# A change to a kernel

A Trainium2 kernel in raw Bass. Each change is traced through the code before it is run; then its result is given, and at the end why.

## The inputs

From the reference program:

~~~python
D_MODEL = 1024
BATCH = 1
SEQ = 256
DEPTH = 2
CTX_LEN = 256
GRID_W = 64
HEAD_DIM = 64
AXIS_DIM = HEAD_DIM // 2
ATTN_WIDTH = D_MODEL // 2
N_Q_HEADS = ATTN_WIDTH // HEAD_DIM
N_KV_HEADS = N_Q_HEADS // 4
KV_WIDTH = N_KV_HEADS * HEAD_DIM
FOURIER_WIDTH = D_MODEL // 4
FOURIER_GROUP = 64
N_FOURIER_GROUPS = FOURIER_WIDTH // FOURIER_GROUP
GMLP_WIDTH = D_MODEL // 4
GMLP_HEAD = 64
N_GMLP_HEADS = GMLP_WIDTH // GMLP_HEAD
CHUNK = 128
Q_BLOCK = 128
MIX_WIDTH = ATTN_WIDTH + FOURIER_WIDTH + GMLP_WIDTH
IN_WIDTH = ATTN_WIDTH + 2 * KV_WIDTH + FOURIER_WIDTH + 2 * GMLP_WIDTH
SPLITS = [ATTN_WIDTH, ATTN_WIDTH + KV_WIDTH, ATTN_WIDTH + 2 * KV_WIDTH,
          ATTN_WIDTH + 2 * KV_WIDTH + FOURIER_WIDTH,
          ATTN_WIDTH + 2 * KV_WIDTH + FOURIER_WIDTH + GMLP_WIDTH]
D_FF = 4 * D_MODEL
ROPE_THETA = 10000.0
EPS = 1e-6
MOBA_HEADS = 4
DIFF_HEADS = 4
DSA_HEADS = 4
DIFF_V_DIM = 2 * HEAD_DIM
IDX_HEADS = 8
IDX_DIM = 64
MOBA_BLOCK = 256
MOBA_TOPK = 3
def setup_inputs(seed=0):
    out = dict(first_inputs(seed))
    for name, value in second_inputs(seed + 1).items():
        if name != "x":
            out[name + "_2"] = value
    return out
def setup_inputs(seed=0):
    import zlib
    import numpy as np
    out = dict(_drawn_inputs(seed))
    spreads = {}
    factors = {'norm1_g': 5.821,
     'norm2_g': 3.144,
     'q_norm_g': 8.0,
     'k_norm_g': 8.0,
     'gmlp_v_g': 8.0,
     'b_spatial': 8.0,
     'q_norm_g_2': 11.096,
     'k_norm_g_2': 10.555,
     'diff_lambda_2': 3.998,
     'diff_subln_g_2': 8.0,
     'ffn_norm_g_2': 7.93}
    for name, (base, spread) in spreads.items():
        noise = np.random.default_rng([zlib.crc32(name.encode()), seed]).standard_normal(out[name].shape)
        drawn = base * np.exp(spread * noise) if base else spread * noise
        out[name] = __import__('jax').numpy.asarray(drawn.astype(out[name].dtype))
    for name, factor in factors.items():
        out[name] = (out[name] * factor).astype(out[name].dtype)
    return out
~~~

## The kernel

This version passes the check below. Parts that the changes do not touch are left out, as marked.

~~~python
from contextlib import ExitStack
import numpy as np
import concourse.bass as bass
# ... lines 4 to 9 stand in the diff
P = 128
D = 1024
KT = D // P
NT = 256
TT = NT // P
DH = 64
EPS = 1e-6
# ... lines 17 to 20 left out
BODY = 4
CW = 256
# ... lines 23 to 30 left out
CONSTS = dict(ident=P, dft_n=TT * 2 * NT, dft_c=P, dft_s=P, cos1=TT * DH, sin1=TT * DH, cos2=TT * DH, sin2=TT * DH,
              mask=NT, sel=2)
def constant_table():
    t = {k: np.zeros((P, w), np.float32) for k, w in CONSTS.items()}
    t["ident"][:] = np.eye(P)
# ... lines 36 to 41 left out
    norm = 1.0 / np.sqrt(NT * DH)
    t["dft_c"][:] = np.kron(np.eye(2), np.cos(ang)) * norm
    t["dft_s"][:] = np.kron(np.eye(2), -np.sin(ang)) * norm
# ... lines 45 to 56 left out
class Tally:
# ... lines 58 to 63 left out
    def static(self, name):
        return self.n.get(name, 0)
    def add(self, name, k=1):
        self.n[name] = self.n.get(name, 0) + k
    def begin(self, it, step):
        self.it, self.step, self.last = it, step, dict(self.n)
    def end(self, times):
        for name, v in list(self.n.items()):
            d = v - self.last.get(name, 0)
            assert d == self.step.get(name, 0), (name, d, self.step.get(name, 0))
            self.n[name] = v + d * (times - 1)
        self.it, self.step = None, {}
def run_chunks(eng, n, count, per_chunk, body, tail=0, least=1):
    m = count - tail
    head = (m - 1) % BODY + 1
    while head < min(least, m):
        head += BODY
    times = (m - head) // BODY
    for j in range(head):
        body(j, j)
    if times == 1:
        for j in range(head, m):
            body(j, j)
    elif times > 1:
        with eng.Fori(0, times) as it:
            n.begin(it, {k: v * BODY for k, v in per_chunk.items()})
            for j in range(BODY):
                body(head + j, it * BODY + (head + j))
            n.end(times)
    for j in range(m, count):
        body(j, j)
def build(nc, A, consts, out, debug=None):
    top = ExitStack()
    with top:
        def sb(name, shape, dt=F32, stack=top):
            return stack.enter_context(nc.sbuf_tensor(name, shape, dt))
        def sem(name):
            return top.enter_context(nc.semaphore(name))
        residual = sb("residual", [P, KT, 2 * NT])
        act_hi = sb("act_hi", [P, KT, NT], F32R)
        act_lo = sb("act_lo", [P, KT, NT], F32R)
# ... lines 105 to 108 left out
        cols, at = {}, 0
        for name, w in CONSTS.items():
            cols[name] = const[:, at:at + w]
            at += w
        ident, sel, mask = cols["ident"], cols["sel"], cols["mask"]
# ... lines 114 to 120 stand in the diff
        mod = sb("mod", [P, 48, 2])
        mscale = sb("mscale", [P, 2, KT, 2])
        norm_g = sb("norm_g", [P, 2, KT])
        gains1 = sb("gains1", [P, 2 * DH + 256])
        w_sp = sb("w_sp", [P, 4, P])
        b_sp = sb("b_sp", [P, 4])
        norm2_g = sb("norm2_g", [P, 2, KT])
# ... lines 128 to 135 stand in the diff
        best = sb("best", [P, 8])
        with ExitStack() as s:
            wide = sb("wide", [P, KT, NT], stack=s)
            rows_in = sb("rows_in", [P, 2 * TT, D], stack=s)
            cond_raw = sb("cond_raw", [P, 4, KT, 2], stack=s)
            mod_rows = sb("mod_rows", [5, 6 * D], stack=s)
        with ExitStack() as s:
            proj1 = sb("proj1", [P, TT, IN1], stack=s)
            q_t = sb("q_t", [P, NQ1 // 2, NT], stack=s)
            kdup = sb("kdup", [P, TT, 2 * NKV1, DH], stack=s)
            probs1 = sb("probs1", [P, 4, 2 * NT], stack=s)
            probs_t1 = sb("probs_t1", [P, 2, 2 * TT, P], stack=s)
            four = sb("four", [P, 2, 2 * NT], stack=s)
            w_sp_t = sb("w_sp_t", [P, 4, P], stack=s)
            gates = sb("gates", [P, TT, 512], stack=s)
            gtmp = sb("gtmp", [P, TT, 512], stack=s)
            tmp1 = [sb(f"tmp1{i}", [P, 512], stack=s) for i in range(3)]
        with ExitStack() as s:
# ... lines 154 to 160 stand in the diff
        probs_t2 = scratch[:, 1, 0:512].rearrange("p (s k n) -> p s k n", s=2, k=TT)
        relu_t = scratch[:, 1, 512:1024].rearrange("p (s n) -> p s n", s=2)
        diff_rows = scratch[:, 2, :].rearrange("p (t n) -> p t n", t=TT)
        score = scratch[:, 2, 0:NT]
        with ExitStack() as s:
            hid_hi = sb("hid_hi", [P, FF1 // P, NT], F32R, stack=s)
            hid_lo = sb("hid_lo", [P, FF1 // P, NT], F32R, stack=s)
            fa = sb("fa", [P, 2, 2 * NT], stack=s)
            fb = sb("fb", [P, 2, 2 * NT], stack=s)
        bank = [top.enter_context(nc.psum_tensor(f"bank{i}", [P, 512], F32)) for i in range(8)]
# ... lines 171 to 174 left out
        drained_act = sem("drained_act")
        squared = sem("squared")
        relued = sem("relued")
        gate_exp = sem("gate_exp")
        gated = sem("gated")
        gate_hi = sem("gate_hi")
        hidden = sem("hidden")
# ... lines 182 to 187 stand in the diff
        norm_hi = sem("norm_hi")
        norm_lo = sem("norm_lo")
        consts_in = sem("consts_in")
# ... lines 191 to 227 left out
        act_order = sem("act_order")
        dve_order = sem("dve_order")
        block = top.enter_context(nc.Block())
        A_ = A
        TOTAL = [0]
        def program(ph):
            ph.load()
            ph.params(0)
            for l in range(DEPTH):
                ph.ada(l)
                ph.modulation(l)
                for s in (1, 0):
# ... lines 240 to 243 left out
                    else:
                        ph.up("rows1", IN1 // CW, dict(w=A_["w_in"], l=l, base=0))
# ... lines 246 to 251 left out
                    ph.down("mix", D // P // 2, dict(w=A_["w_out"], l=l), s, 16)
                    if debug == ("wout", l, s): return ph.finish()
                    ph.norm(s, 1, 1)
                    ph.up("relu2", FF1 // CW, dict(w=A_["w_mlp1"], l=l, base=0))
                    ph.down("hidden", FF1 // P // 2, dict(w=A_["w_mlp2"], l=l), s, 40)
                    if debug == ("layer", l, s): return ph.finish()
                if l + 1 < DEPTH:
                    ph.params(l + 1)
            for l in range(DEPTH):
                ph.params2(l)
                ph.norm(0, 2, 0)
                ph.up("rows2", -(-IN2 // CW), dict(w=A_["w_in_2"], l=l, base=0))
# ... lines 264 to 266 left out
                ph.down("mix", D // P // 2, dict(w=A_["w_out_2"], l=l), 0, None)
                ph.norm(0, 2, 1)
                ph.up("silu", FF2 // P, dict(w=A_["w_gate_2"], w2=A_["w_up_2"], l=l, base=0))
                ph.down("hidden", FF2 // P // 2, dict(w=A_["w_down_2"], l=l), 0, None, last=l == DEPTH - 1)
                if debug == ("layer2", l, 0): return ph.finish()
            ph.finish()
        PER_CHUNK = {}
        def tiles(ap, k):
            return ap.rearrange("p (k n) -> p k n", k=k)
# ... lines 276 to 281 stand in the diff
            def params(self, l): self.n.add("params", 1)
            params2 = params
            def ada(self, l): self.chunks("ada", 24)
            def up(self, kind, count, w): self.chunks(kind, count)
            def down(self, kind, count, w, s, gate, last=False):
                self.chunks("down", count)
                self.n.add("residual", KT)
            def chunks(self, kind, count):
                self.n.add("chunks", count)
                if kind in ("rows1", "rows2", "ada"):
                    self.n.add("drained_act", count)
                if kind == "relu2":
                    self.n.add("drained_act", count)
                    self.n.add("hidden", count)
                if kind == "silu":
                    self.n.add("gated", count)
                    self.n.add("hidden", count)
            def modulation(self, l): self.n.add("mod", 1)
            def norm(self, s, b, which):
                self.n.add("norm", 1)
# ... lines 302 to 306 left out
            def attend1(self, s):
                self.n.add("scores", 16)
# ... lines 309 to 323 left out
            def attend2(self, l):
                self.n.add("scores", 32)
# ... lines 326 to 328 left out
            def finish(self): pass
        def items1(s):
            keys = TT if s == 1 else 2 * TT
            out = []
            for h in range(NQ1):
                kv, half = h // (NQ1 // NKV1), DH * (h % 2)
                for qt in range(TT):
                    q = q_t[half:half + DH, h // 2, qt * P:(qt + 1) * P]
                    k = k_t[half:half + DH, kv, 0:keys * P]
                    v = [v_rows[:, i, kv * DH:(kv + 1) * DH] for i in range(keys)]
                    o = bank[6 + h // 4][half:half + DH, (h // 2 % 2) * NT + qt * P:(h // 2 % 2) * NT + (qt + 1) * P]
                    out.append(dict(scores=[(q, k, None)], keys=keys, v=v, o=o,
                                    done=(6 + h // 4, 2 * (h // 4)) if h % 4 == 3 and qt == TT - 1 else None))
            return out
        PAIR = dict(mq=0, mk=2, dq=4, dk=8, sq=12, sk=14, iq=16, ik=20)
        def pair(name, h, lo, hi):
            half = DH * (h % 2)
            return pairs_t[half:half + DH, PAIR[name] + h // 2, lo:hi]
        def causal(qt):
            return mask[:, P:2 * P] if qt == 0 else mask[:, :]
        def items2():
            out = []
            for h in range(4):
                for qt in range(TT):
# ... lines 353 to 359 stand in the diff
                for qt in range(TT):
                    n = (qt + 1) * P
                    half = DH * (h % 2)
                    o = bank[7][half:half + DH, h // 2 * NT + qt * P:h // 2 * NT + (qt + 1) * P]
                    out.append(dict(scores=[(pair("sq", h, qt * P, n), pair("sk", h, 0, n), seen[:, qt, 0:n])],
                                    keys=qt + 1, o=o, done=(7, 6) if h == 3 and qt == TT - 1 else None,
                                    v=[proj2[:, i, SV + h * DH:SV + (h + 1) * DH] for i in range(qt + 1)]))
            for qt in range(TT):
# ... lines 368 to 374 stand in the diff
            return out
        class Sync(Phases):
            def load(self):
# ... lines 378 to 381 left out
            def chunk_loads(self, count, pieces, tail=0):
                e, n = self.e, self.n
                base = n.static("chunks")
                def body(j, at):
                    slot = (base + j) % RAW
                    if n.static("chunks") >= RAW:
                        e.wait_ge(lo_ready, n("halves", -2 * (RAW - 1)))
                    for dst, src in pieces(slot, j, at):
                        e.dma_start(dst, src).then_inc(raw_loaded[slot], 16)
                    n.add("chunks", 1)
                    n.add("halves", 2)
                run_chunks(e, n, count, dict(chunks=1, halves=2), body, tail)
            def kslices(self, w, l, base, width):
                src = w[l].rearrange("(k p) n -> p k n", p=P)
                def pieces(slot, j, at):
                    dst = tiles(raw[:, slot, :], KT)
                    wd = min(CW, width - j * CW)
                    for h in range(2):
                        yield (dst[:, 4 * h:4 * h + 4, 0:wd], src[:, 4 * h:4 * h + 4, bass.ds(at * CW + base, wd)])
                return pieces
            def ada(self, l):
                self.chunk_loads(24, self.kslices(A_["w_ada"], l, 0, 6 * D))
            def up(self, kind, count, w):
                if kind != "silu":
                    width = {"rows1": count * CW, "rows2": IN2, "relu2": FF1}[kind]
# ... lines 407 to 423 left out
            def finish(self):
                rows = rows_in[:, 0:TT, :]
                for t in range(TT):
                    self.e.wait_ge(final_rows, KT // 2 * (t + 1))
                    self.e.dma_start(out[0].rearrange("(t p) n -> p t n", p=P)[:, t, :], rows[:, t, :]).then_inc(stored, 16)
                self.e.wait_ge(stored, 16 * TT)
        class Pool(Phases):
            def load(self):
                super().load()
                nc.gpsimd.memset(ones[:], 1.0).then_inc(preset, 1)
                nc.gpsimd.memset(neg_half[:], -0.5).then_inc(preset, 1)
# ... lines 435 to 445 left out
            def params(self, l):
# ... lines 447 to 451 left out
                at = 0
                for k, w in (("q_norm_g", DH), ("k_norm_g", DH), ("gmlp_v_g", 256)):
                    e.dma_start(gains1[:, at:at + w], A_[k][l:l + 1, :].broadcast_to([P, w])).then_inc(params_in, 16)
                    at += w
# ... lines 456 to 458 left out
            def params2(self, l):
# ... lines 460 to 464 left out
                for i, k in enumerate(("q_norm_g_2", "k_norm_g_2")):
                    e.dma_start(gains2[:, :, i, :], A_[k][l:l + 1].broadcast_to([P, 3, DH])).then_inc(params_in, 16)
                e.dma_start(tiles(lam_in[:], 4), A_["diff_lambda_2"][l:l + 1].broadcast_to([P, 4, DH])).then_inc(params_in, 16)
                e.dma_start(sub_g[:], A_["diff_subln_g_2"][l:l + 1, :].broadcast_to([P, P])).then_inc(params_in, 16)
                self.n.add("params", 1)
            def power(self, w):
                self.e.wait_ge(var_ready, self.n("pow", 1))
# ... lines 472 to 478 stand in the diff
                    for h in ([] if kv_only else [NQ1]) + [NKV1]:
                        self.power(h)
                self.n.add("heads", 1)
            def spatial_gate(self):
                self.power(4 * TT)
                self.n.add("gmlp", 1)
            def heads2(self, l):
                for t in range(TT):
                    for h in (8, 16, 8):
                        self.power(h)
            def attend2(self, l):
                for t in range(TT):
                    self.power(4)
# ... lines 492 to 498 left out
        class Scalar(Phases):
# ... lines 500 to 502 left out
            def order(self, ins):
                ins.then_inc(act_order, 1)
                self.n.add("act_order", 1)
                self.e.wait_ge(act_order, self.n("act_order"))
            def split(self, k):
                n, e = self.n, self.e
                c = n.static("chunks") + k
                e.wait_ge(raw_loaded[c % RAW], self.loaded(c, k))
                for h in range(2):
                    if 2 * c + h >= SPLIT:
                        e.wait_ge(multiplied, n("halves", 2 * k + h + 1 - SPLIT))
                    nc.scalar.copy(w_hi[:, (2 * c + h) % SPLIT, :], raw[:, c % RAW, h * 1024:(h + 1) * 1024]).then_inc(hi_ready, 1)
            def loaded(self, c, k):
# ... lines 516 to 538 stand in the diff
                    self.e.wait_ge(preset, 2)
                    nc.scalar.copy(mod_rows[0:4, bass.ds(at * CW, CW)], b[0:4, 0:CW]).then_inc(drained_act, 1)
                    self.n.add("drained_act", 1)
                if l == 0:
                    self.e.wait_ge(turned_out, 8)
                self.stream(24, "ada", drain, dict(drained_act=1))
            def up(self, kind, count, w):
                n, e = self.n, self.e
                if kind in ("rows1", "rows2"):
                    dst = proj1 if kind == "rows1" else proj2
                    width = IN2 if kind == "rows2" else IN1
                    def drain(j, at):
                        wd = min(CW, width - j * CW - w["base"])
                        src = tiles(bank[j % 4][:], TT)[:, :, 0:wd]
                        e.wait_ge(preset, 2)
                        nc.scalar.copy(dst[:, :, bass.ds(at * CW + w["base"], wd)], src).then_inc(drained_act, 1)
                        n.add("drained_act", 1)
                    self.stream(count, kind, drain, dict(drained_act=1), 1 if kind == "rows2" else 0)
                elif kind == "relu2":
                    def drain(j, at):
                        if j >= 2:
                            e.wait_ge(hidden, n("hidden", -1))
                        nc.scalar.activation(fa[:, j % 2, :], bank[j % 4][:], ACT.Relu).then_inc(drained_act, 1)
                        n.add("drained_act", 1)
                        n.add("hidden", 1)
                        e.wait_ge(drained_act, n("drained_act"))
                        e.wait_ge(preset, 2)
                        nc.scalar.activation(hid_hi[:, bass.ds(at * 2, 2), :], tiles(fa[:, j % 2, :], 2),
                                             ACT.Square).then_inc(squared, 1)
                    self.stream(count, kind, drain, dict(drained_act=1, hidden=1))
                else:
# ... lines 570 to 582 stand in the diff
            def norm(self, s, b, which):
                n, e = self.n, self.e
                e.wait_ge(residual_new, n("residual"))
                if n.static("v_kept"):
                    e.wait_ge(v_kept, n("v_kept"))
# ... lines 588 to 593 stand in the diff
                n.add("norm", 1)
                n.add("pow", 1)
            def turn_out(self, dst, src, scale=None):
                n, e = self.n, self.e
                e.wait_ge(turned, n("turned", 1))
                if scale is None:
                    nc.scalar.copy(dst, src).then_inc(turned_out, 1)
                else:
                    nc.scalar.mul(dst, src, scale).then_inc(turned_out, 1)
# ... lines 603 to 605 left out
            def heads1(self, s, kv_only):
                kt0 = 0 if s == 1 else TT
                self.e.wait_ge(drained_act, self.n("drained_act"))
                nc.scalar.copy(v_rows[:, kt0:kt0 + TT, :], proj1[:, :, V1:V1 + 2 * DH]).then_inc(v_kept, 1)
                self.n.add("v_kept", 1)
                if not kv_only:
                    for i in range(2):
                        self.turn_out(q_t[:, 2 * i:2 * i + 2, :], tiles(bank[self.n.static("turned") % 4][:], 2), DH ** -0.5)
                self.turn_out(k_t[:, :, kt0 * P:(kt0 + TT) * P], tiles(bank[self.n.static("turned") % 4][:], 2))
                self.n.add("heads", 1)
                self.n.add("pow", TT * (1 if kv_only else 2))
            def attention(self, items, probs, probs_t):
                n, e = self.n, self.e
                s0, i0 = n.static("scores"), n.static("items")
                first = [0]
                for it in items:
                    first.append(first[-1] + len(it["scores"]))
                def exps(j):
                    for s in range(first[j], first[j + 1]):
                        width = items[j]["keys"] * P
# ... lines 626 to 662 left out
            def spatial_gate(self):
# ... lines 664 to 666 left out
                nc.scalar.activation(gtmp[:], gtmp[:], ACT.Tanh, scale=float(np.sqrt(2 / np.pi))).then_inc(gelu_tanh, 1)
# ... lines 668 to 691 left out
            def attend2(self, l):
                n, e = self.n, self.e
                e.wait_ge(lam_sums, l + 1)
                nc.scalar.activation(lam[:, 2:4], lam[:, 0:2], ACT.Exp).then_inc(lam_exp, 1)
# ... lines 696 to 701 left out
            def finish(self):
                n, e = self.n, self.e
                for t in range(TT):
                    for i in range(2):
                        e.wait_ge(turned, n("turned", 1))
                        for q in range(2):
                            nc.scalar.copy(rows_in[:, t, i * 512 + q * 256:i * 512 + (q + 1) * 256],
                                           bank[i + 2 * t][:, q * 256:(q + 1) * 256]).then_inc(final_rows, 1)
                        n.add("turned", 1)
        class Vector(Phases):
            def order(self, ins):
                ins.then_inc(dve_order, 1)
                self.n.add("dve_order", 1)
                self.e.wait_ge(dve_order, self.n("dve_order"))
            def split(self, k):
                n, e = self.n, self.e
                c = n.static("chunks") + k
                for h in range(2):
                    e.wait_ge(hi_ready, n("halves", 2 * k + h + 1))
# ... lines 721 to 742 stand in the diff
                self.order(nc.vector.reciprocal(cond_raw[:, 1], cond_raw[:, 1]))
                e.wait_ge(cond_in, 32)
                self.order(nc.vector.tensor_tensor(cond_raw[:, 2], cond_raw[:, 0], cond_raw[:, 1], ALU.mult))
                self.order(nc.vector.tensor_copy(cond[:, :, 0:2], cond_raw[:, 2]))
# ... lines 747 to 752 stand in the diff
            def modulation(self, l):
                n, e = self.n, self.e
                e.wait_ge(mod_full, l + 1)
                self.order(nc.vector.tensor_copy(mod[:], bank[4][:, 0:96].rearrange("p (j s) -> p j s", s=2)))
                e.wait_ge(params_in, params_until("params", l))
                for i in range(2):
                    sc = mod[:, 8 + 24 * i:16 + 24 * i, :]
                    self.order(nc.vector.tensor_scalar(mscale[:, i], sc, 1.0, None, ALU.add))
                    self.order(nc.vector.tensor_tensor(mscale[:, i], mscale[:, i],
                                                       norm_g[:, i, :].unsqueeze(2).broadcast_to([P, KT, 2]), ALU.mult))
                n.add("mod", 1)
            def up(self, kind, count, w):
                n, e = self.n, self.e
                if kind in ("rows1", "rows2"):
                    self.stream(count, None, None, 1 if kind == "rows2" else 0)
# ... lines 768 to 797 stand in the diff
                e.wait_ge(multiplied, n("halves"))
                for d in range(KT):
                    x = residual[:, d, s * NT:(s + 1) * NT]
# ... lines 801 to 805 left out
                n.add("residual", KT)
            def norm(self, s, b, which):
                n, e = self.n, self.e
# ... lines 809 to 821 stand in the diff
                                                          mod[:, 24 * which + k, s:s + 1], ALU.mult, ALU.add)
                        else:
                            ins = nc.vector.tensor_scalar(wide[:, k, :], wide[:, k, :], norm2_g[:, which, k:k + 1], None, ALU.mult)
                    ins.then_inc(modulated, 1)
                for h in range(2):
                    e.wait_ge(norm_hi, 2 * n("norm") + h + 1)
                    nc.vector.tensor_tensor(act_lo[:, 4 * h:4 * h + 4, :], wide[:, 4 * h:4 * h + 4, :],
                                            act_hi[:, 4 * h:4 * h + 4, :].bitcast(F32), ALU.subtract).then_inc(norm_lo, 1)
                n.add("norm", 1)
# ... lines 831 to 839 left out
            def power(self):
                self.n.add("pow", 1)
                self.e.wait_ge(rstd_ready, self.n("pow"))
            def head_norm(self, x, heads, gain, table, dst, tmp):
                t0, t1, t2 = (tiles(t[:, 0:heads * DH], heads) for t in tmp)
                src = x
                if gain is not None:
                    self.order(nc.vector.tensor_tensor(t0, x, x, ALU.mult))
                    self.order(nc.vector.tensor_reduce(variance[:, 0:heads], t0, AX.X, ALU.add))
                    nc.vector.tensor_scalar(variance[:, 0:heads], variance[:, 0:heads], 1.0 / DH, EPS, ALU.mult,
                                            ALU.add).then_inc(var_ready, 1)
                    self.power()
                    self.order(nc.vector.tensor_tensor(t0, x, rstd[:, 0:heads].unsqueeze(2).broadcast_to([P, heads, DH]), ALU.mult))
# ... lines 853 to 876 left out
            def heads1(self, s, kv_only):
                n, e = self.n, self.e
                e.wait_ge(drained_act, n("drained_act"))
# ... lines 880 to 892 left out
            def attention(self, items, probs):
# ... lines 894 to 898 left out
                def maxima(j):
                    for s in range(first[j], first[j + 1]):
                        width = items[j]["keys"] * P
# ... lines 902 to 912 left out
                for j, it in enumerate(items):
# ... lines 914 to 916 left out
                    width = it["keys"] * P
                    e.wait_ge(exped, s0 + first[j + 1])
                    if it.get("diff"):
# ... lines 920 to 923 left out
                        nc.vector.scalar_tensor_tensor(probs[:, s % 4, 0:width], probs[:, s % 4, 0:width], total[:, s:s + 1],
                                                       probs[:, (s + 1) % 4, 0:width], ALU.mult, ALU.subtract).then_inc(prob_ready, 1)
# ... lines 926 to 939 left out
            def spatial_gate(self):
# ... lines 941 to 953 left out
                nc.vector.tensor_scalar(variance[:, 0:4 * TT], variance[:, 0:4 * TT], 1.0 / DH, EPS, ALU.mult,
                                        ALU.add).then_inc(var_ready, 1)
# ... lines 956 to 973 left out
            def heads2(self, l):
                n, e = self.n, self.e
                e.wait_ge(drained_act, n("drained_act"))
# ... lines 977 to 988 left out
            def index2(self):
# ... lines 990 to 993 left out
                for i in range(IH * TT):
# ... lines 995 to 1012 left out
                    nc.vector.tensor_tensor(sn, sn, causal(t), ALU.add).then_inc(seen_ready, 1)
# ... lines 1014 to 1021 left out
            def attend2(self, l):
# ... lines 1023 to 1026 left out
                for t in range(TT):
# ... lines 1028 to 1031 left out
                    nc.vector.tensor_scalar(variance[:, 0:4], variance[:, 0:4], 1.0 / (2 * DH), EPS, ALU.mult, ALU.add).then_inc(var_ready, 1)
# ... lines 1033 to 1039 left out
        class Tensor(Phases):
# ... lines 1041 to 1044 left out
            def stream(self, count, multiply, free=None, extra=None, tail=0):
                n, e = self.n, self.e
                def body(j, at):
                    if free is not None and (j >= 4 or n.it is not None):
                        e.wait_ge(free[0], n(free[1], -3))
                    for h in range(2):
                        e.wait_ge(lo_ready, n("halves", h + 1))
                        slot = (2 * n.static("chunks") + h) % SPLIT
                        multiply(j, at, h, w_hi[:, slot, :], w_lo[:, slot, :]).then_inc(multiplied, 1)
                    n.add("chunks", 1)
                    n.add("halves", 2)
                    if free is not None:
                        n.add(free[1], 1)
                per = dict(chunks=1, halves=2)
                if free is not None:
                    per[free[1]] = 1
                run_chunks(e, n, count, per, body, tail, 4 if free is not None else 1)
# ... lines 1062 to 1073 left out
            def ada(self, l):
# ... lines 1075 to 1080 left out
                self.stream(24, multiply, (drained_act, "drained_act"))
            def modulation(self, l):
                n, e = self.n, self.e
                e.wait_ge(drained_act, n("drained_act"))
# ... lines 1085 to 1090 left out
            def up(self, kind, count, w):
                n, e = self.n, self.e
                e.wait_ge(norm_lo, 2 * n("norm"))
                if kind in ("rows1", "rows2"):
                    width = IN2 if kind == "rows2" else IN1
# ... lines 1096 to 1103 left out
                    self.stream(count, multiply, (drained_act, "drained_act"), tail=1 if kind == "rows2" else 0)
                    return
                def multiply(j, at, h, hi, lo):
# ... lines 1107 to 1112 left out
                self.stream(count, multiply, (drained_act, "drained_act") if kind == "relu2" else (gated, "gated"))
                n.add("hidden", count)
            def down(self, kind, count, w, s, gate, last=False):
                n, e = self.n, self.e
                if kind == "mix":
                    e.wait_ge(mix_lo, n("mix"))
                    src = (act_hi, act_lo)
                else:
                    e.wait_ge(hidden, n("hidden"))
                    src = (hid_hi, hid_lo)
                def multiply(j, at, h, hi, lo):
                    x = [a[:, bass.ds(at * 2 + h, 1), :] for a in src]
                    for d in range(KT):
# ... lines 1126 to 1128 left out
                self.stream(count, multiply, tail=self.tail(count))
                n.add("residual", KT)
            def norm(self, s, b, which):
                n, e = self.n, self.e
# ... lines 1133 to 1140 stand in the diff
                n, e = self.n, self.e
                if wait:
                    e.wait_ge(turned_out, n("turned", -3))
                for i, x in enumerate(srcs):
                    ins = nc.tensor.transpose(b[:, i * P:(i + 1) * P], x, ident)
                ins.then_inc(turned, 1)
                n.add("turned", 1)
            def heads1(self, s, kv_only):
                n, e = self.n, self.e
                e.wait_ge(rows_ready, n("rows", TT))
                if not kv_only:
                    for i in range(2):
                        self.turn(bank[n.static("turned") % 4], [proj1[:, t, (2 * i + j) * P:(2 * i + j + 1) * P]
                                                                 for j in range(2) for t in range(TT)])
                self.turn(bank[n.static("turned") % 4], [kdup[:, t].rearrange("p h d -> p (h d)")[:, j * P:(j + 1) * P]
# ... lines 1156 to 1159 left out
            def attention(self, items, probs, probs_t):
                n, e = self.n, self.e
                s0, i0 = n.static("scores"), n.static("items")
                first = [0]
                for it in items:
                    first.append(first[-1] + len(it["scores"]))
                def score_(j):
                    for i, (q, k, m) in enumerate(items[j]["scores"]):
                        s = first[j] + i
                        width = items[j]["keys"] * P
                        if s >= 4:
                            e.wait_ge(exped, s0 + s - 3)
# ... lines 1172 to 1178 stand in the diff
                    e.wait_ge(prob_t, i0 + j + 1)
                    if it.get("diff") and j == 16:
                        e.wait_ge(mix_lo, n("mix", 2))
                    for k, v in enumerate(it["v"]):
                        pt = probs_t[:, j % 2, k, :]
                        a, b = (pt, v) if it.get("diff") else (v, pt)
                        ins = nc.tensor.matmul(it["o"], a, b, start=k == 0, stop=k == it["keys"] - 1)
                    ins.then_inc(mixed, 1)
                score_(0)
                for j, it in enumerate(items):
# ... lines 1189 to 1196 left out
                    for k in range(it["keys"]):
                        ins = nc.tensor.transpose(bank[4 + j % 2][:, k * P:(k + 1) * P], probs[:, s % 4, k * P:(k + 1) * P], ident)
                    ins.then_inc(prob_turned, 1)
                values(len(items) - 1)
                n.add("scores", first[-1])
# ... lines 1202 to 1207 left out
            def fourier(self):
                n, e = self.n, self.e
                e.wait_ge(exped, n("scores"))
# ... lines 1211 to 1281 left out
            def finish(self):
                n, e = self.n, self.e
                e.wait_ge(residual_new, n("residual"))
                for t in range(TT):
                    for i in range(2):
                        for k in range(4):
                            ins = nc.tensor.transpose(bank[i + 2 * t][:, k * P:(k + 1) * P],
                                                      residual[:, 4 * i + k, (FIN * NT) + t * P:(FIN * NT) + (t + 1) * P], ident)
                        ins.then_inc(turned, 1)
                        n.add("turned", 1)
# ... lines 1292 to 1294 left out
        TOTAL[0] = counter.n.static("chunks")
# ... lines 1296 to 1326 left out
~~~

## The check

Each version is built for the chip and then run in the instruction-level simulator with its race detector on. The run must end, and the outputs must be finite and agree with the reference within bounds. A version can fail by a data race, a semaphore race, a deadlock, NaN or inf, wrong values, a read of memory that it has not written, or a refusal by the build. The simulator fills memory that was never written with NaN and refuses most reads of bytes that still belong to an earlier tile.

## Change 1, to the kernel above

~~~diff
--- before.py
+++ after.py
@@ -4,6 +4,7 @@
 from concourse import mybir
 F32 = mybir.dt.float32
 F32R = mybir.dt.float32r
+BF16 = mybir.dt.bfloat16
 ALU = mybir.AluOpType
 ACT = mybir.ActivationFunctionType
 AX = mybir.AxisListType
@@ -114,7 +115,7 @@
         dft_n = cols["dft_n"].rearrange("p (t n) -> p t n", t=TT)
         rope = {b: [cols[f"{f}{b}"].rearrange("p (t d) -> p t d", t=TT) for f in ("cos", "sin")] for b in (1, 2)}
         ones = sb("ones", [P, P])
-        neg_half = sb("neg_half", [P, NT])
+        neg_half = sb("neg_half", [P, DH])
         cond = sb("cond", [P, KT, P], F32R)
         k_t = sb("k_t", [P, NKV1, 2 * NT])
         v_rows = sb("v_rows", [P, 2 * TT, NKV1 * DH])
@@ -128,8 +129,11 @@
         gains2 = sb("gains2", [P, 3, 2, DH])
         lam_in = sb("lam_in", [P, 4 * DH])
         sub_g = sb("sub_g", [P, 2 * DH])
-        variance = sb("variance", [P, NT])
-        rstd = sb("rstd", [P, NT])
+        variance = sb("variance", [P, DH])
+        rstd = sb("rstd", [P, DH])
+        diag = sb("diag", [P, TT, P])
+        ident_b = sb("ident_b", [P, P], BF16)
+        mask_b = sb("mask_b", [P, P], BF16)
         neg_max = sb("neg_max", [P, 64])
         total = sb("total", [P, 64])
         lam = sb("lam", [P, 8])
@@ -154,7 +158,7 @@
             proj2 = sb("proj2", [P, TT, IN2], stack=s)
             pairs_t = sb("pairs_t", [P, 21, NT], stack=s)
             ikdup = sb("ikdup", [P, TT, 2, DH], stack=s)
-            seen = sb("seen", [P, TT, NT], stack=s)
+            seen = sb("seen", [P, TT, NT], BF16, stack=s)
             scratch = sb("scratch", [P, 3, 1024], stack=s)
         tmp2 = [scratch[:, i, :] for i in range(3)]
         probs2 = scratch[:, 0, :].rearrange("p (s n) -> p s n", s=4)
@@ -182,6 +186,8 @@
         residual_new = sem("residual_new")
         squares = sem("squares")
         sums = sem("sums")
+        rstd_diag = sem("rstd_diag")
+        rstd_wide = sem("rstd_wide")
         var_ready = sem("var_ready")
         rstd_ready = sem("rstd_ready")
         modulated = sem("modulated")
@@ -276,6 +282,7 @@
         class Phases:
             def __init__(self, eng):
                 self.e, self.n = eng, Tally()
+                self.behind = False
             def tail(self, count):
                 return BODY if self.n.static("chunks") + count == TOTAL[0] else 0
             def load(self): self.n.add("turned", 8)
@@ -353,7 +360,7 @@
                     n = (qt + 1) * P
                     half = DH * (h % 2)
                     o = bank[6][half:half + DH, h // 2 * NT + qt * P:h // 2 * NT + (qt + 1) * P]
-                    out.append(dict(scores=[(pair("mq", h, qt * P, n), pair("mk", h, 0, n), causal(qt))], keys=qt + 1,
+                    out.append(dict(scores=[(pair("mq", h, qt * P, n), pair("mk", h, 0, n), mask_b[:])], keys=qt + 1,
                                     v=[proj2[:, i, MV + h * DH:MV + (h + 1) * DH] for i in range(qt + 1)], o=o,
                                     done=(6, 0) if h == 3 and qt == TT - 1 else None))
             for h in range(4):
@@ -368,7 +375,7 @@
                 for h in range(4):
                     n = (qt + 1) * P
                     o = bank[6 + qt][:, h * P:(h + 1) * P]
-                    out.append(dict(scores=[(pair("dq", 2 * h + i, qt * P, n), pair("dk", 2 * h + i, 0, n), causal(qt))
+                    out.append(dict(scores=[(pair("dq", 2 * h + i, qt * P, n), pair("dk", 2 * h + i, 0, n), mask_b[:])
                                             for i in range(2)],
                                     keys=qt + 1, o=o, diff=True, done=(6 + qt, ("rows", qt)) if h == 3 else None,
                                     v=[proj2[:, i, DV + h * P:DV + (h + 1) * P] for i in range(qt + 1)]))
@@ -472,7 +479,7 @@
                 nc.gpsimd.tensor_tensor(rstd[:, 0:w], variance[:, 0:w], neg_half[:, 0:w], ALU.pow).then_inc(rstd_ready, 1)
                 self.n.add("pow", 1)
             def norm(self, s, b, which):
-                self.power(NT)
+                self.power(TT)
                 self.n.add("norm", 1)
             def heads1(self, s, kv_only):
                 for t in range(TT):
@@ -516,23 +523,32 @@
                 v = 32 * (c // RAW + 1)
                 s = self.n.step.get("chunks", 0)
                 return v + self.n.it * (32 * (s // RAW)) if self.n.it is not None and s else v
-            def stream(self, count, kind, drain, extra=None, tail=0):
+            def stream(self, count, kind, drain, extra=None, tail=0, finish=None):
                 n = self.n
+                self.catch_up()
                 def body(j, at):
-                    if n.static("chunks") + 1 < TOTAL[0]:
-                        self.split(1)
                     if drain:
                         self.e.wait_ge(multiplied, n("halves", 2))
                         drain(j, at)
+                    if j < count - 1 and n.static("chunks") + 2 < TOTAL[0]:
+                        self.split(2)
+                    if finish:
+                        finish(j, at)
                     n.add("chunks", 1)
                     n.add("halves", 2)
-                run_chunks(self.e, n, count, dict(chunks=1, halves=2, **(extra or {})), body, tail)
+                run_chunks(self.e, n, count, dict(chunks=1, halves=2, **(extra or {})), body, max(tail, 1))
+                self.behind = n.static("chunks") + 1 < TOTAL[0]
+            def catch_up(self):
+                if self.behind:
+                    self.behind = False
+                    self.split(1)
             def load(self):
                 super().load()
                 e = self.e
                 e.wait_ge(cond_in, 32)
                 nc.scalar.activation(cond_raw[:, 1, :, :], cond_raw[:, 0, :, :], ACT.Exp, scale=-1.0).then_inc(cond_exp, 1)
                 self.split(0)
+                self.split(1)
             def ada(self, l):
                 def drain(j, at):
                     b = bank[j % 4]
@@ -570,13 +586,16 @@
                     def drain(j, at):
                         if j >= 2:
                             e.wait_ge(hidden, n("hidden", -1))
-                        nc.scalar.activation(fa[:, j % 2, 0:NT], bank[j % 4][:, 0:NT], ACT.Exp, scale=-1.0).then_inc(gate_exp, 1)
+                        ex = fa[:, j % 2, 0:NT]
+                        self.order(nc.scalar.activation(ex, bank[j % 4][:, 0:NT], ACT.Exp, scale=-1.0))
+                        nc.scalar.add(ex, ex, 1.0).then_inc(gate_exp, 1)
+                    def finish(j, at):
                         n.add("hidden", 1)
                         n.add("gated", 1)
                         e.wait_ge(gated, n("gated"))
                         e.wait_ge(preset, 2)
                         nc.scalar.copy(hid_hi[:, bass.ds(at, 1), :], tiles(fb[:, j % 2, 0:NT], 1)).then_inc(gate_hi, 1)
-                    self.stream(count, kind, drain, dict(hidden=1, gated=1))
+                    self.stream(count, kind, drain, dict(hidden=1, gated=1, act_order=1), finish=finish)
             def down(self, kind, count, w, s, gate, last=False):
                 self.stream(count, kind, None, tail=self.tail(count))
                 self.n.add("residual", KT)
@@ -588,6 +607,7 @@
                 for h in range(2):
                     nc.scalar.activation(wide[:, 4 * h:4 * h + 4, :], residual[:, 4 * h:4 * h + 4, s * NT:(s + 1) * NT],
                                          ACT.Square).then_inc(squares, 1)
+                self.catch_up()
                 for h in range(2):
                     e.wait_ge(modulated, 2 * n("norm") + h + 1)
                     nc.scalar.copy(act_hi[:, 4 * h:4 * h + 4, :], wide[:, 4 * h:4 * h + 4, :]).then_inc(norm_hi, 1)
@@ -721,22 +741,32 @@
                     slot = (2 * c + h) % SPLIT
                     nc.vector.tensor_tensor(w_lo[:, slot, :], raw[:, c % RAW, h * 1024:(h + 1) * 1024],
                                             w_hi[:, slot, :].bitcast(F32), ALU.subtract).then_inc(lo_ready, 1)
-            def stream(self, count, drain, extra=None, tail=0):
+            def stream(self, count, drain, extra=None, tail=0, finish=None):
                 n = self.n
+                self.catch_up()
                 def body(j, at):
-                    if n.static("chunks") + 1 < TOTAL[0]:
-                        self.split(1)
                     if drain:
                         drain(j, at)
+                    if j < count - 1 and n.static("chunks") + 2 < TOTAL[0]:
+                        self.split(2)
+                    if finish:
+                        finish(j, at)
                     n.add("chunks", 1)
                     n.add("halves", 2)
-                run_chunks(self.e, n, count, dict(chunks=1, halves=2, **(extra or {})), body, tail)
+                run_chunks(self.e, n, count, dict(chunks=1, halves=2, **(extra or {})), body, max(tail, 1))
+                self.behind = n.static("chunks") + 1 < TOTAL[0]
+            def catch_up(self):
+                if self.behind:
+                    self.behind = False
+                    self.split(1)
             def load(self):
                 n, e = self.n, self.e
                 for k in range(KT):
                     e.wait_ge(turned, k + 1)
                     nc.vector.tensor_copy(residual[:, k, :], bank[k][:]).then_inc(turned_out, 1)
                 n.add("turned", 8)
+                nc.vector.tensor_copy(ident_b[:], ident)
+                nc.vector.tensor_copy(mask_b[:], causal(0))
                 self.order(nc.vector.memset(cond[:].bitcast(mybir.dt.uint32), 0))
                 e.wait_ge(cond_exp, 1)
                 self.order(nc.vector.tensor_scalar(cond_raw[:, 1], cond_raw[:, 1], 1.0, None, ALU.add))
@@ -747,6 +777,7 @@
                 nc.vector.tensor_tensor(cond[:, :, 2:4], cond_raw[:, 2], cond[:, :, 0:2].bitcast(F32),
                                         ALU.subtract).then_inc(cond_ready, 1)
                 self.split(0)
+                self.split(1)
             def ada(self, l):
                 self.stream(24, None)
                 self.n.add("drained_act", 24)
@@ -768,30 +799,32 @@
                     n.add("drained_act", count)
                 elif kind == "relu2":
                     def drain(j, at):
+                        e.wait_ge(drained_act, n("drained_act", 1))
+                        self.order(nc.vector.tensor_tensor(fb[:, j % 2, :], fa[:, j % 2, :], fa[:, j % 2, :], ALU.mult))
+                    def finish(j, at):
                         n.add("drained_act", 1)
                         n.add("hidden", 1)
-                        e.wait_ge(drained_act, n("drained_act"))
-                        self.order(nc.vector.tensor_tensor(fb[:, j % 2, :], fa[:, j % 2, :], fa[:, j % 2, :], ALU.mult))
                         e.wait_ge(squared, n("squared", 1))
                         n.add("squared", 1)
                         nc.vector.tensor_tensor(hid_lo[:, bass.ds(at * 2, 2), :], tiles(fb[:, j % 2, :], 2),
                                                 hid_hi[:, bass.ds(at * 2, 2), :].bitcast(F32), ALU.subtract).then_inc(hidden, 1)
-                    self.stream(count, drain, dict(drained_act=1, hidden=1, squared=1, dve_order=1))
+                    self.stream(count, drain, dict(drained_act=1, hidden=1, squared=1, dve_order=1), finish=finish)
                 else:
                     def drain(j, at):
                         ex, b, f = fa[:, j % 2, 0:NT], bank[j % 4], fb[:, j % 2, 0:NT]
                         e.wait_ge(gate_exp, n("silus", 1))
-                        self.order(nc.vector.tensor_scalar(ex, ex, 1.0, None, ALU.add))
                         self.order(nc.vector.reciprocal(ex, ex))
                         self.order(nc.vector.tensor_tensor(ex, b[:, 0:NT], ex, ALU.mult))
                         nc.vector.tensor_tensor(f, b[:, NT:2 * NT], ex, ALU.mult).then_inc(gated, 1)
+                    def finish(j, at):
+                        f = fb[:, j % 2, 0:NT]
                         n.add("silus", 1)
                         n.add("hidden", 1)
                         n.add("gated", 1)
                         e.wait_ge(gate_hi, n("silus"))
                         nc.vector.tensor_tensor(hid_lo[:, bass.ds(at, 1), :], tiles(f, 1),
                                                 hid_hi[:, bass.ds(at, 1), :].bitcast(F32), ALU.subtract).then_inc(hidden, 1)
-                    self.stream(count, drain, dict(silus=1, hidden=1, gated=1, dve_order=3))
+                    self.stream(count, drain, dict(silus=1, hidden=1, gated=1, dve_order=2), finish=finish)
             def down(self, kind, count, w, s, gate, last=False):
                 n, e = self.n, self.e
                 self.stream(count, None, None, self.tail(count))
@@ -809,13 +842,18 @@
                 if b == 2:
                     e.wait_ge(params_in, params_until("params2", self.layer2))
                 e.wait_ge(sums, n("norm", 1))
-                nc.vector.tensor_scalar(variance[:], bank[0][:, 0:NT], 1.0 / D, EPS, ALU.mult, ALU.add).then_inc(var_ready, 1)
+                nc.vector.tensor_scalar(variance[:, 0:TT], bank[0][:, 0:TT], 1.0 / D, EPS, ALU.mult, ALU.add).then_inc(var_ready, 1)
                 n.add("pow", 1)
                 e.wait_ge(rstd_ready, n("pow"))
+                for t in range(TT):
+                    ins = nc.vector.tensor_scalar(diag[:, t, :], ident, rstd[:, t:t + 1], None, ALU.mult)
+                ins.then_inc(rstd_diag, 1)
+                self.catch_up()
+                e.wait_ge(rstd_wide, n("norm", 1))
                 x = residual[:, :, s * NT:(s + 1) * NT]
                 for h in range(2):
                     self.order(nc.vector.tensor_tensor(wide[:, 4 * h:4 * h + 4, :], x[:, 4 * h:4 * h + 4, :],
-                                                       rstd[:].unsqueeze(1).broadcast_to([P, 4, NT]), ALU.mult))
+                                                       bank[1][:, 0:NT].unsqueeze(1).broadcast_to([P, 4, NT]), ALU.mult))
                     for k in range(4 * h, 4 * h + 4):
                         if b == 1:
                             ins = nc.vector.tensor_scalar(wide[:, k, :], wide[:, k, :], mscale[:, which, k, s:s + 1],
@@ -1133,8 +1171,12 @@
                 for k in range(KT):
                     if k % 4 == 0:
                         e.wait_ge(squares, 2 * n("norm") + k // 4 + 1)
-                    ins = nc.tensor.matmul(bank[0][:, 0:NT], ones[:], wide[:, k, :], start=k == 0, stop=k == KT - 1)
+                    for t in range(TT):
+                        ins = nc.tensor.matmul(bank[0][:, t:t + 1], wide[:, k, t * P:(t + 1) * P], ones[:, 0:1],
+                                               start=k == 0 and t == 0, stop=True, skip_group_check=True)
                 ins.then_inc(sums, 1)
+                e.wait_ge(rstd_diag, n("norm", 1))
+                nc.tensor.matmul(bank[1][:, 0:NT], ones[:], diag[:].rearrange("p t n -> p (t n)"), start=True, stop=True).then_inc(rstd_wide, 1)
                 n.add("norm", 1)
                 n.add("pow", 1)
             def turn(self, b, srcs, wait=True):
@@ -1172,7 +1214,7 @@
                         o = bank[s % 4][:, 0:width]
                         ins = nc.tensor.matmul(o, q, k, start=True, stop=m is None)
                         if m is not None:
-                            ins = nc.tensor.matmul(o, ident, m, start=False, stop=True)
+                            ins = nc.tensor.matmul(bank[s % 4][:, width - m.shape[-1]:width], ident_b[:], m, start=False, stop=True)
                         ins.then_inc(scored, 1)
                 def values(j):
                     it = items[j]
~~~

### Trace

1. Hunks in order.
- BF16 name.
- `neg_half`, `variance`, `rstd` narrow from 256 to 64 columns. New `diag` [P,2,128] f32, and `ident_b`, `mask_b` [P,128] bf16.
- `seen` becomes bf16.
- Semaphores `rstd_diag`, `rstd_wide`. Flag `behind`.
- `items2` masks become `mask_b[:]`.
- Pool norm: `self.power(TT)`.
- Scalar `stream`: splits two chunks ahead, `finish`, `max(tail, 1)`, `catch_up`. `load` also does `split(1)`.
- Scalar silu: the +1 moves to Scalar. Scalar norm gains `catch_up`.
- Vector: the same stream changes, the bf16 copies, relu2/silu cut in two, norm through `diag` and bank 1.
- Tensor norm: sums in bank 0 columns 0 and 1, broadcast into bank 1. Tensor scores: mask matmul over the last `m.shape[-1]` columns.

2. Space: 3 x 192 x 4 = 2304 bytes go, 1024 + 512 come, and `seen` gives back 1024. The total falls. The widths used are TT = 2, heads 8, 2, 16, 4, and 4*TT = 8, all at most 64.

3. Do the two norm columns spoil each other in bank 0? `start=k == 0 and t == 0` clears the bank's bits; t=1, k=0 then finds column 1 clear and overwrites; later k add. The Trainium skill's PSUM page gives exactly this idiom for groups in disjoint columns, and says `last_mm` has no observable effect on hardware, so there `stop=True` each time does no harm. Value: out[m] = sum over p of wide[p, k, tP+m], a token sum per partition. Correct.

4. Is bank 1 free in norm? Its write waits `rstd_diag`, raised by Vector after its own reads of earlier banks and after `sums`, hence after Scalar's squares. The next write, chunk 1 of `up` where `up` has one, waits `norm_lo`, raised after Vector read bank 1. `diag` is rewritten only after the previous `rstd_wide`. `ones^T @ diag` gives rstd[n] on every partition. The Vector multiply has one PSUM input. Closed.

5. Who writes `ident_b` and `mask_b`? Vector in `load`, after `turned`, which Tensor raises from transposes with `ident`. Whether the mask columns arrive in the same DMA is in left-out lines. Tensor reads the copies only in layer 2, many Vector semaphores later. For qt=1 the width is 256, so columns 128:256 get the triangle; for qt=0 the offset is 0; `seen` has width n and offset 0. This agrees with `causal`, given zeros in the left half. Mask magnitude and the first write into `seen` are left out.

6. Silu: `self.order(...Exp)` then `nc.scalar.add(ex, ex, 1.0).then_inc(gate_exp, 1)`. One act_order per body matches `act_order=1`. Vector now has two ordered ops, matching `dve_order=2`. Could Scalar overwrite `fa[j % 2]` early? Its finish of j-1 waits `gated`, which follows Vector's reads of j-2. Closed.

7. Split two ahead, ordinary stream, for example ada with count 24. tail=1, m=23, head=22%4+1=3, times=5, then one peeled body. j=0 splits chunk 2 and j=22 splits chunk 24; j=23 splits none; `behind` makes `catch_up` split chunk 25 with k=1. Slot reuse waits `multiplied` 2k+h+1-SPLIT; SPLIT is left out. If it is 4, the wait is halves+1 and halves+2, already passed on Scalar after its drain. The Vector split follows `hi_ready`. Sync reloads raw after the lo split. Order holds.

8. Does `max(tail, 1)` suit every count? relu2 with 4096/256 = 16: m=15, head=3, times=3, one peeled. Mix with 4: m=3, head=3, one peeled. What of count 1? Then m = 0, and `head = (m - 1) % BODY + 1` gives (-1)%4+1 = 4. `while head < min(least, m)` does nothing, times = (0-4)//4 = -1, yet `for j in range(head): body(j, j)` runs four bodies, and `for j in range(m, count)` runs a fifth. Five bodies for one chunk. Before the change tail was 0: m=1, head=1, one body.

9. Is there a one-chunk stream? `heads1(s, kv_only)` exists in every engine and the key-only branch of `up` stands in left-out lines 240-243, beside an `else` holding the full `up("rows1", IN1 // CW, ... base=0)`. The printed support for another base is `w["base"]` and Sync's `"rows1": count * CW`. Keys and values are 2*KV_WIDTH = 2*2*64 = 256 columns, exactly CW = 256. So the key-only projection is one chunk; the width fits no other whole count. The call itself is unseen, so this is strongly implied rather than printed.

10. Following it. Scalar's body j=0 waits `multiplied` +2, drains, does not split because `j < count - 1` is 0 < 0, and adds a chunk. Body j=1 waits `multiplied` for the next chunk. Tensor's own stream passes tail 0 and runs one body for this call, then goes to the turns for K and on to the next norm. There it waits `squares`, which only Scalar raises. The Scalar queue is still held at `multiplied`. Even if chunk C was split ahead, Tensor will not multiply it before that norm and the next `up`.

11. Do Vector or Pool release it? Vector's extra bodies have no drain and no split, so it moves on with a count four too high. It then meets the next norm's `sums`, which Tensor cannot raise. Nobody increments `multiplied`. No semaphore in the cycle has another source.

12. Does the build stop first? In the extra drains wd = min(256, 1536-512-256j) is at least 256 for j up to 3, so slices stay legal. Later the `n.static("chunks") + count == TOTAL[0]` test misses; this shifts code but asserts nothing printed.

13. Weighing: the norm rewrite, bf16 masks and reordered drains close on printed lines. The fault met first is the one-chunk key-only stream, where forced tail 1 makes five bodies and Scalar waits for products Tensor never makes. It holds on every schedule if that call has count 1. The forecast is a hang.

Verdict before the run: it deadlocks (chance of passing: 16 in 100).

### Result

The version deadlocked.

~~~text
DeadlockException: Deadlock detected!
simulate(): machine quiescent with 59 timeline(s) still parked — deadlock:
  core 0 I-11689: parked on SemWait { wait: SyncWait { sync_type: semaphore, id: 115, ant_name: Some("squares"), wait_mode: sem_ge_imm, wait_value: Some(11), wait_reg: None }, receive_overhead_ns: 29 }
  core 0 I-1333: parked on SemWait { wait: SyncWait { sync_type: semaphore, id: 119, ant_name: Some("var_ready"), wait_mode: sem_ge_imm, wait_value: Some(18), wait_reg: None }, receive_overhead_ns: 35 }
[cut]
~~~

## Trying a fix

Steps 8 to 10 found it. Tensor waits `squares` 11 = 2*5+0+1 in its sixth norm; `var_ready` 18 is Pool's, and the cut hides the rest. `run_chunks` must give zero head bodies when `m` is 0; mending it there cures both `stream` methods.

~~~diff
--- before.py
+++ after.py
@@ -77,5 +77,5 @@
 def run_chunks(eng, n, count, per_chunk, body, tail=0, least=1):
     m = count - tail
-    head = (m - 1) % BODY + 1
+    head = (m - 1) % BODY + 1 if m else 0
     while head < min(least, m):
         head += BODY
~~~

A one-chunk stream with tail 1 now has head 0, times 0 and one peeled body, so Scalar reaches the next norm. `behind` still makes `catch_up` split the chunk two after it, and larger counts are unchanged. Layer 2 has not run yet: the mask matmul that stops only part of the score columns, the bf16 `seen` and the silu order may hide a second fault, though the printed lines close. A pass is more likely than not. Chance of passing: 80 in 100.

The patched version passed the check.

The run confirms that one peeled body for a one-chunk stream clears the deadlock, and that the norm, mask and silu hunks pass beside it in the simulator; none was tested alone, and the patched version was not run on a chip. The patch cures the fault, adds no wait and gives up no part of the change. Both `stream` methods could instead force the tail only where `count` exceeds 1. The try leaned on step 9's unprinted one-chunk call.

## Why change 1 failed

The rule comes from the code: a helper that peels a tail must run head, loop and tail bodies that add up to `count`, also where nothing is left before the tail. Before the change the key-only stream had tail 0, so m was 1 and one body ran. The Trainium skill's page on debugging hangs lists unsatisfiable semaphore waits as a cause, so a chip would be expected to hang too (not run).

The trace in hindsight. The forecast of a hang was right, by the true cause; step 8 decided it, and steps 10 and 11 followed it to the cycle.

Step 9 says "`heads1(s, kv_only)` exists in every engine"; the print shows it for Pool, Scalar, Vector and Tensor, and one for Sync could stand only in left-out lines.

Step 9's one-chunk call and step 12's base 512 rested on left-out lines. The repair settles the call: it changes `run_chunks` only where m is 0, which a forced tail of 1 gives for a one-chunk stream. The base stays unprinted.

Step 5's mask contents and step 7's SPLIT of 4 were also unseen. The patched version keeps those lines and passes in the simulator, which does not print either value.

To carry over. When a peeled tail is forced on a shared loop helper, run its head arithmetic for the smallest count, where count minus tail is 0 and Python's modulo turns -1 into `BODY - 1`, so the head runs `BODY` bodies. Then compare the number of bodies with the engines whose tail did not change.
